# Modulated transformer block with attention, long convolution and gated feed-forward

A Trainium2 kernel in Tile, and a series of changes to it. Each change is traced through the code, then its result is given.

Matrix products run as three F32R matmuls in `mm3`, over a high half copied by Activation and a low half that `sub` writes on DVE or Pool. The generator `filters` prepares the long-convolution spectra and is advanced by `background` between the matmuls of the projections. The feed-forward part runs under `tc.manual_schedule`, which fixes the order of PE, Activation, DVE and Pool to the order of the code. There `seq` lists block products, and `ahead` fetches raw blocks into five `raw` slots of `wp` and prepares their halves some products early; for `p == 8` the low-half subtractions wait in `held` until just before the next `ahead`. Tile places tiles in slots and supplies the semaphores between all engines.

## The inputs

The reference program's inputs, by name, type and shape:

~~~text
x: float32 [1, 1024, 1024]
c: float32 [1, 1024]
ctx: float32 [1, 256, 1024]
c_ctx: float32 [1024]
w_mod: float32 [1, 1024, 6144]
b_mod: float32 [1, 6144]
norm1_w: float32 [1, 1024]
norm2_w: float32 [1, 1024]
w_in: float32 [1, 1024, 5120]
b_in: float32 [1, 5120]
q_norm_w: float32 [1, 128]
k_norm_w: float32 [1, 128]
hy_conv_w: float32 [1, 3, 1536]
hy_conv_b: float32 [1, 1536]
filt_w1: float32 [1, 33, 64]
filt_b1: float32 [1, 64]
filt_w_inner: float32 [1, 2, 64, 64]
filt_b_inner: float32 [1, 2, 64]
filt_freq: float32 [1, 64]
filt_w_out: float32 [1, 64, 2048]
hy_skip: float32 [1, 2, 512]
w_attn_out: float32 [1, 1024, 1024]
w_hy_out: float32 [1, 512, 1024]
w_o: float32 [1, 1024, 1024]
b_o: float32 [1, 1024]
w_up: float32 [1, 1024, 5632]
b_up: float32 [1, 5632]
ffn_conv_w: float32 [1, 3, 5632]
ffn_conv_b: float32 [1, 5632]
w_down: float32 [1, 2816, 1024]
b_down: float32 [1, 1024]
final_norm_w: float32 [1024]
~~~

## The kernel

This version passes the check below. Parts that the changes do not touch are left out, as marked.

~~~python
import math
import numpy as np
import concourse.bass as bass
import concourse.tile as tile
from concourse import mybir
from concourse.masks import make_identity
F32 = mybir.dt.float32
F32R = mybir.dt.float32r
AF = mybir.ActivationFunctionType
ALU = mybir.AluOpType
AX = mybir.AxisListType
PSUM = bass.MemoryType.PSUM
P = 128
D = 1024
L = 1024
LC = 256
KT = 8
NH = 8
HD = 128
NKEY = LC + L
DFF = 2816
NJ = DFF // P
EPS = 1e-6
# ... lines 24 to 26 left out
VCOLS = {}
# ... lines 28 to 32 left out
NV = _n
def cmat(v):
    return np.ascontiguousarray(np.asarray(v).reshape(-1, P).T)
def host_layout(i):
# ... lines 37 to 50 left out
    def chunks(w):
        k, n = w.shape
        return np.ascontiguousarray(
            w.reshape(k // 256, 2, P, n // 256, 256).transpose(3, 0, 2, 1, 4).reshape(n // 256, k // 256, P, 512))
# ... lines 55 to 57 left out
    def streams(v):
        return np.concatenate([v[..., 1024:1536], v[..., 0:512], v[..., 512:1024]], axis=-1)
# ... lines 60 to 67 left out
    def ag(v):
        return np.ascontiguousarray(v.reshape(v.shape[:-1] + (2, NJ, P)).swapaxes(-3, -2).reshape(v.shape))
# ... lines 70 to 108 left out
    cols = np.tile(np.arange(64), L // 64).astype(f)
# ... lines 110 to 141 left out
def build(tc, A, out, stop=99):
    nc = tc.nc
    V, S, G, T, SY = nc.vector, nc.scalar, nc.gpsimd, nc.tensor, nc.sync
    R = lambda t: t.bitcast(F32R)
    B32 = lambda t: t.bitcast(F32)
    ld, st = SY.dma_start, nc.scalar.dma_start
    def sub(out, a, b, eng=V):
        eng.tensor_tensor(out=out, in0=a, in1=b, op=ALU.subtract)
    def tt(out, a, b, op, eng=V):
        eng.tensor_tensor(out=out, in0=a, in1=b, op=op)
    def stt(out, a, s, b, op0=ALU.mult, op1=ALU.add, eng=V):
        eng.scalar_tensor_tensor(out=out, in0=a, scalar=s, in1=b, op0=op0, op1=op1)
    def mm3(o, lh, ll, rh, rl, start, stop, more=False):
        T.matmul(o, lh, rh, start=start, stop=False, skip_group_check=more)
        T.matmul(o, lh, rl, start=False, stop=False, skip_group_check=more)
        last_mm[0] = T.matmul(o, ll, rh, start=False, stop=stop, skip_group_check=more)
# ... lines 158 to 168 left out
    gp = tc.alloc_tile_pool(name="gp", bufs=1, reuse_waits="tile")
    ident = gp.tile([P, P], F32, name="ident")
    make_identity(nc, ident)
    vecs = gp.tile([P, NV], F32, name="vecs")
    ld(out=vecs, in_=A["vecs"])
    one = gp.tile([P, 1], F32, name="one")
    V.memset(one, 1.0)
    ones = gp.tile([P, 1], F32R, name="ones")
    S.copy(out=ones, in_=one)
    epst = gp.tile([P, 1], F32, name="epst")
    V.memset(epst, EPS)
    def vec(name, k=None, n=1):
        o, w = VCOLS[name]
        return vecs[:, o:o + w] if k is None else vecs[:, o + k:o + k + n]
    stat = tc.alloc_tile_pool(name="stat", bufs=3, reuse_waits="tile")
    def rsqrt(ss, n, dim, nm=None):
        v = stat.tile([P, n], F32, name="rs_v", tag=f"rs_v{n}")
        r = stat.tile([P, n], F32, name="rs_r", tag=nm or f"rs_r{n}", bufs=1 if nm else 3)
        u = stat.tile([P, n], F32, name="rs_u", tag=f"rs_u{n}")
# ... lines 188 to 194 left out
    def conv_bias(n, b, w, cb, nm):
        cbias = gp.tile([P, n], F32, name=f"cbias_{nm}")
        edge = gp.tile([P, n, 2], F32, name=f"edge_{nm}")
# ... lines 198 to 213 left out
    pmm = tc.alloc_tile_pool(name="pmm", bufs=2, space=PSUM, reuse_waits="tile")
    ptr = tc.alloc_tile_pool(name="ptr", bufs=1, space=PSUM, reuse_waits="tile")
    pfh = tc.alloc_tile_pool(name="pfh", bufs=1, space=PSUM, reuse_waits="tile")
    pfk = tc.alloc_tile_pool(name="pfk", bufs=2, space=PSUM, reuse_waits="tile")
    tabp = tc.alloc_tile_pool(name="tabp", bufs=1, side="right", reuse_waits="tile")
    tfh = tabp.tile([P, 18, P], F32R, name="tfh")
    tfl = tabp.tile([P, 18, P], F32R, name="tfl")
    fp = tc.alloc_tile_pool(name="fp", bufs=1, side="right", reuse_waits="tile")
    HV = (slice(0, 64), slice(64, 128))
    hms = fp.tile([P, L], F32R, name="hms")
    wo = fp.tile([P, 2, 1024], F32, name="wo")
    fvec = fp.tile([P, 4], F32, name="fvec")
    hm = fp.tile([P, 512], F32, name="hm", tag="X", bufs=2)
    fwi = fp.tile([P, 192], F32, name="fwi", tag="dec0")
    fw1 = fp.tile([33, 64], F32, name="fw1", tag="dec1")
    kz = fp.tile([33, L], F32, name="kz", tag="z")
    wo_raw = fp.tile([P, 2, 1024], F32, name="wo_raw", tag="uv")
# ... lines 231 to 234 left out
    MAGIC = 12582912.0
    PI1 = 6.28125
    PI2 = float(np.float32(2 * math.pi - PI1))
    PIL = 3.1415925
    mlp = {}
    for layer in range(3):
        w = 512 if layer < 2 else L
        g = fp.tile([P, w], F32, name="g", tag="od")
        n = fp.tile([P, w], F32, name="n", tag="ev")
        ps = None
        for h, hv in enumerate(HV):
            if ps is None or layer == 2:
                ps = pfk.tile([P, 512], F32, name="fk", tag="fk")
# ... lines 248 to 263 left out
    hs = fp.tile([P, L], F32, name="hs", tag="z")
# ... lines 265 to 267 left out
    def wo_load():
        ld(out=wo_raw, in_=A["f_wo"].rearrange("p (a b) -> p a b", a=2))
        tt(wo[:, 0], wo_raw[:, 0], wo_raw[:, 1], ALU.add)
        sub(wo[:, 1], wo_raw[:, 0], wo_raw[:, 1])
    def fwd_tab(slot):
        o, n = (0, 4) if slot == 0 else (2 * slot + 2, 2)
        return [(tfh[:, o + k], tfl[:, o + k]) for k in range(n)]
    def dft16(pool, z, nx, neg=False):
        g, plus, minus = (-1, ALU.subtract, ALU.add) if neg else (1, ALU.add, ALU.subtract)
        uv = pool.tile([P, 2, 4, 256], F32, name="uv", tag="uv")
        ev = pool.tile([P, 4, 256], F32, name="ev", tag="ev")
        od = pool.tile([P, 8, 256], F32, name="od", tag="od")
        new = lambda: pool.tile([P, 2, 256], F32, name="X", tag="X", bufs=nx)
        sub(uv[:, 0, 1:4], z[:, 1:4], z[:, 7:4:-1])
        tt(uv[:, 1, 1:4], z[:, 1:4], z[:, 7:4:-1], ALU.add)
        tt(uv[:, 0, 0], z[:, 0], z[:, 4], ALU.add)
        sub(uv[:, 1, 0], z[:, 0], z[:, 4])
        tt(ev[:, 0:2], uv[:, :, 1], uv[:, :, 3], ALU.add)
        ep, em = uv[:, 0, 0], uv[:, 1, 0]
        U, W = uv[:, 0], uv[:, 1]
        stt(od[:, 0], U[:, 2], C2, z[:, 0])
        stt(od[:, 1], U[:, 2], -C2, z[:, 0])
        stt(od[:, 2], W[:, 2], g * C2, z[:, 4], ALU.mult, plus)
        stt(od[:, 3], W[:, 2], g * C2, z[:, 4], ALU.mult, minus)
        tt(ev[:, 2], ep, W[:, 2], ALU.add)
        X = new()
        tt(X[:, 0], ev[:, 2], ev[:, 1], ALU.add)
        sub(X[:, 1], ev[:, 2], ev[:, 1])
        yield 0, X
        X = new()
        sub(X[:, 0], ep, W[:, 2])
        sub(X[:, 1], *((U[:, 3], U[:, 1]) if neg else (U[:, 1], U[:, 3])))
        yield 4, X
        sub(ev[:, 3], W[:, 1], W[:, 3])
        X = new()
        stt(X[:, 0], ev[:, 3], C2, em)
        stt(X[:, 1], ev[:, 0], g * C2, U[:, 2], ALU.mult, plus)
        yield 2, X
        X = new()
        stt(X[:, 0], ev[:, 3], -C2, em)
        stt(X[:, 1], ev[:, 0], g * C2, U[:, 2], ALU.mult, minus)
        yield 6, X
        S.mul(out=od[:, 4:6], in_=uv[:, :, 1], mul=C1)
        S.mul(out=od[:, 6:8], in_=uv[:, :, 1], mul=C3)
        stt(od[:, 4], U[:, 3], C3, od[:, 4])
        stt(od[:, 7], W[:, 3], g * C1, od[:, 7], ALU.mult, plus)
        X = new()
        tt(X[:, 0], od[:, 0], od[:, 4], ALU.add)
        tt(X[:, 1], od[:, 7], od[:, 2], ALU.add)
        yield 1, X
        X = new()
        sub(X[:, 0], od[:, 0], od[:, 4])
        sub(X[:, 1], od[:, 7], od[:, 2])
        yield 7, X
        stt(od[:, 6], U[:, 3], -C1, od[:, 6])
        stt(od[:, 5], W[:, 3], -g * C3, od[:, 5], ALU.mult, plus)
        X = new()
        tt(X[:, 0], od[:, 1], od[:, 6], ALU.add)
        tt(X[:, 1], od[:, 5], od[:, 3], ALU.add)
        yield 3, X
        X = new()
        sub(X[:, 0], od[:, 1], od[:, 6])
        sub(X[:, 1], od[:, 5], od[:, 3])
        yield 5, X
    def split(pool, X, bufs, nm="X", eng=V):
        h = pool.tile([P, 2, 256], F32R, name="Xh", tag=nm + "h", bufs=bufs)
        S.copy(out=h, in_=X)
        l = pool.tile([P, 2, 256], F32R, name="Xl", tag=nm + "l", bufs=bufs)
        sub(l, X, h, eng)
        return h, l
    decs = {}
    def filters():
        for half in range(2):
            for order in range(2):
                for kind in range(2):
                    z = fp.tile([P, 8, 256], F32, name="z", tag="z")
                    c0 = order * 512 + half * 256
                    wh = fp.tile([P, 256], F32R, name="woh", tag="woh")
                    S.copy(out=wh, in_=wo[:, kind, c0:c0 + 256])
                    wl = fp.tile([P, 256], F32R, name="wol", tag="wol")
                    sub(wl, wo[:, kind, c0:c0 + 256], wh)
                    for a2 in range(4):
                        if order == kind == 0:
                            decs[a2] = fp.tile([P, 2, 256], F32, name="dec", tag=f"dec{a2}")
                            ld(out=decs[a2], in_=A["k_dec"][half][:, a2 * 512:a2 * 512 + 512].rearrange(
                                "p (a c) -> p a c", a=2))
                        ps = pfh.tile([P, 2, 256], F32, name="fh", tag="fh")
# ... lines 355 to 359 left out
                    if kind == 0:
                        skip = fp.tile([1, 256], F32, name="skip", tag="ks", bufs=2)
# ... lines 362 to 364 left out
                    def forward(slot, Xh, Xl):
                        tb = fwd_tab(slot)
                        ps = pfk.tile([P, 2, 256], F32, name="fk", tag="fk")
                        if slot == 0:
                            m = (0, 1) if kind == 0 else (2, 3)
                        else:
                            m = (0, 1) if kind == 0 else (1, 0)
                        mm3(ps[:, 0], *tb[m[0]], Xh[:, 0], Xl[:, 0], True, False)
                        mm3(ps[:, 0], *tb[m[1]], Xh[:, 1], Xl[:, 1], False, True)
                        if slot == 0:
                            ks = fp.tile([P, 256], F32, name="ks", tag="ks", bufs=2)
                            S.copy(out=ks, in_=ps[:, 0])
                            if kind == 0:
                                (rh, rl) = tb[2]
                                mm3(ps[0:1, 1], rh[:, 0:1], rl[:, 0:1], Xh[:, 0], Xl[:, 0], True, True)
                                st(out=k_d[order, half, :, 0], in_=ks)
                                kd = fp.tile([P, 256], F32, name="ks", tag="ks", bufs=2)
                                S.copy(out=kd, in_=ps[:, 0])
                                S.copy(out=kd[0:1], in_=ps[0:1, 1])
                                st(out=k_d[order, half, :, 1], in_=kd)
                            else:
                                V.memset(ks[0:1], 0.0)
                                ld(out=k_d[order, half, :, 2], in_=ks)
                        else:
                            ks = fp.tile([P, 256], F32, name="ks", tag="ks", bufs=2)
                            S.copy(out=ks, in_=ps[:, 0])
                            st(out=k_d[order, half, :, 1 + 2 * slot + kind], in_=ks)
                    ahead = []
                    for slot, X in dft16(fp, z, 2, kind == 0):
                        ahead.append((slot, *split(fp, X, 2)))
                        yield
                        if len(ahead) > 1:
                            forward(*ahead.pop(0))
                            yield
                    forward(*ahead.pop(0))
                    yield
    bg = filters()
    def background(n=1):
        for _ in range(n):
            if next(bg, "end") == "end":
                return
    sc = gp.tile([P, KT, 2], F32, name="sc")
    S.activation(out=sc, in_=vec("cc").rearrange("p (k s) -> p k s", s=2), func=AF.Silu)
    xp = tc.alloc_tile_pool(name="xp", bufs=3, side="right", reuse_waits="tile")
    hTh, hTl = {}, {}
    def hT_pool(h):
        pool = tc.alloc_tile_pool(name=f"hp{h}", bufs=1, reuse_waits="tile")
        hTh[h] = pool.tile([P, KT, 512], F32R, name=f"hTh{h}")
        hTl[h] = pool.tile([P, KT, 512], F32R, name=f"hTl{h}")
        return pool
    hps = [hT_pool(0)]
    wp = tc.alloc_tile_pool(name="wp", bufs=1, reuse_waits="tile")
    def raw_tile():
        return wp.tile([P, 512], F32, name="raw", tag="raw", bufs=3)
    def load_w(src, pool=None, eng=V, nraw=3, nhi=6):
        pl = pool or wp
        res = []
        for i in range(len(src) if isinstance(src, list) else src.shape[0]):
            if isinstance(src, list):
                raw = src[i]
            else:
                raw = pl.tile([P, 2, 256], F32, name="raw", tag="raw", bufs=nraw)
                ld(out=raw, in_=src[i].rearrange("p (k c) -> p k c", k=2))
            hi = pl.tile([P, 2, 256], F32R, name="whi", tag="whi", bufs=nhi)
            S.copy(out=hi, in_=raw)
            lo = pl.tile([P, 2, 256], F32R, name="wlo", tag="wlo", bufs=nhi)
            sub(lo, raw, hi, eng)
            for k in range(2):
                res.append((hi[:, k], lo[:, k]))
        return res
    stg = tc.alloc_tile_pool(name="stg", bufs=6, reuse_waits="tile")
    def x_load(src, t, pool):
        xt = pool.tile([P, D], F32, name="xt", tag="xt")
        ld(out=xt, in_=src[t * P:(t + 1) * P])
        return xt
    def norm_stat(xs, c0, nm):
        ss = stat.tile([P, 2], F32, name="ss", tag="ss2")
# ... lines 442 to 452 left out
    mp = tc.alloc_tile_pool(name="mp", bufs=1, reuse_waits="tile")
    WMB, CTXK, BG0 = 5, 5, 4
    TABK = {3: (0,), 4: (1, 2), 5: (3, 4)}
    BGK, WOK = {5: 4}, 1
    rows = [pmm.tile([P, L], F32, name="mm", tag="mm") for _ in range(2)]
    for k in range(KT):
        for n in range(2):
            if n and k < 4:
                wm = stg.tile([P, 1024], F32, name="wm", tag="xt")
            else:
                wm = mp.tile([P, 1024], F32, name="wm", tag="wm", bufs=WMB)
# ... lines 464 to 483 left out
    mrow = [mp.tile([2, 1024], F32, name="mrow", tag="wm", bufs=WMB) for n in range(2)]
# ... lines 485 to 487 left out
    pm = ptr.tile([P, 512], F32, name="tr", tag="tr")
# ... lines 489 to 494 left out
    mod1 = gp.tile([P, 16, 2], F32, name="mod1")
# ... lines 496 to 501 left out
    hfp = tc.alloc_tile_pool(name="hfp", bufs=4, side="right", reuse_waits="tile")
    def norm_in(xs, r, s, c0, late=False):
# ... lines 504 to 506 left out
        for c0_ in range(0, KT, 2):
            if late:
                ps = ptr.tile([P, 2, 256], F32, name="tr", tag="tr")
            elif c0_ % 4 == 0:
                ps = pmm.tile([P, 4, 256], F32, name="mm", tag="mm")
            n = ps.shape[1]
            hf = hfp.tile([P, 2, 256], F32, name="hf", tag="hf")
# ... lines 514 to 525 left out
    def qk_pool(n):
        pool = tc.alloc_tile_pool(name="qk", bufs=1, side="right", reuse_waits="tile")
        qkn = pool.tile([P, n, P], F32, name="qkn")
# ... lines 529 to 531 left out
    def brow_load(pool, ci):
        b = pool.tile([P, 256], F32, name="brow", tag="brow", bufs=nbrow[0])
        ld(out=b, in_=A["b_qkv"][ci].partition_broadcast(P))
        return b
    def proj_tok(pool, w, cols, kind, ci, br, qkn, tabs, key0, tok0, nb, bgn=0):
        ps = pmm.tile([P, 4, 256], F32, name="mm", tag="mm")
# ... lines 538 to 545 left out
        def norm_rope(j):
            qr = pool.tile([P, 2, 2, P], F32, name="qr", tag="qr", bufs=nb)
# ... lines 548 to 553 left out
            ss = stat.tile([P, 4], F32, name="ss", tag="ss4")
            A_ = pool.tile([P, 2, 2, P], F32, name="ropeA", tag="A", bufs=nb)
# ... lines 556 to 564 left out
            else:
                t0 = tok0 // P + j
                B_ = pool.tile([P, 2, 2, P], F32, name="ropeB", tag="B")
# ... lines 568 to 572 left out
        def transposed(j, A_):
            tp = ptr.tile([P, 2, 2, P], F32, name="tr", tag="tr")
# ... lines 575 to 578 left out
            sh = pool.tile([P, 2, 256], F32, name="sth", tag="sth", bufs=nb)
# ... lines 580 to 602 left out
    xq = tc.alloc_tile_pool(name="xq", bufs=1, side="right", reuse_waits="tile")
# ... lines 604 to 616 left out
    hyp = tc.alloc_tile_pool(name="hyp", bufs=2, side="right", reuse_waits="tile")
    bcol = lambda m: vec("bg", m)
    def proj_ch(w, m2, bgn=0, hs=(0, 1), ps=None):
        ps = pmm.tile([P, L], F32, name="mm", tag="mm") if ps is None else ps
        for h in hs:
            cs = slice(512 * h, 512 * h + 512)
            for k in range(KT):
                hi, lo = w[k]
                mm3(ps[:, cs], hi[:, m2 * P:m2 * P + P], lo[:, m2 * P:m2 * P + P], hTh[h][:, k], hTl[h][:, k],
                    k == 0, k == KT - 1)
                if k % 4 == 3:
                    background(bgn)
        return ps
    def other_tables():
# ... lines 631 to 633 left out
        for src, dst, n in inv_r:
            raw = hyp.tile([P, 512], F32, name="traw", tag="traw", bufs=1)[:, 0:n * P]
            ld(out=raw, in_=src)
            hi = hyp.tile([P, 512], F32R, name="thi", tag="thi", bufs=1)[:, 0:n * P]
            S.copy(out=hi, in_=raw)
            lo = hyp.tile([P, 512], F32R, name="tlo", tag="tlo", bufs=1)[:, 0:n * P]
            sub(lo, raw, hi)
            st(out=dst[:, 0], in_=B32(hi).rearrange("p (a b) -> p a b", b=P))
            ld(out=dst[:, 1], in_=B32(lo).rearrange("p (a b) -> p a b", b=P))
            yield
    tabs = other_tables()
    PACE = (4, 2, 3, 2, 3, 3)
    TABM = range(2, 12)
    hyq = []
    hy_st = {}
    def hy_post(m, ps):
        if m % 2 == 0:
            hy_st[m // 2] = hyp.tile([P, 8, 256], F32, name="hst", tag="hst", bufs=1)
        hs = hy_st[m // 2]
        u = hyp.tile([P, L], F32, name="u", tag="u")
        conv = dwconv(u, ps, vec("hyw"), 12, m, *hyc)
        def tail():
            for a4 in range(2):
                tp = ptr.tile([P, 4, P], F32, name="tr", tag="tr")
# ... lines 658 to 686 left out
    cp = tc.alloc_tile_pool(name="cp", bufs=1, reuse_waits="tile")
    pz = tc.alloc_tile_pool(name="pz", bufs=2, space=PSUM, reuse_waits="tile")
    pv = tc.alloc_tile_pool(name="pv", bufs=1, space=PSUM, reuse_waits="tile")
    ptr = tc.alloc_tile_pool(name="ptr2", bufs=1, space=PSUM, reuse_waits="tile")
    class ZBlocks:
        def __init__(self, Vt):
            self.b = Vt.rearrange("p s k c -> p (s k) c")
# ... lines 694 to 702 left out
    def zio(Vt):
        b = Vt.rearrange("p s k c -> p (s k) c")
        return ((slice(0, 5, 4), b[:, 0:2]), (slice(1, 4), b[:, 10:16:2]), (slice(5, 8), b[:, 11:16:2]))
    def idft16(Vt, z, gate, after=None):
        sd = cp.tile([P, 8, 256], F32, name="sd", tag="od")
# ... lines 708 to 713 left out
        t = cp.tile([P, 8, 256], F32, name="t", tag="uv")
# ... lines 715 to 729 left out
        al = cp.tile([P, 4, 256], F32, name="al", tag="ev")
# ... lines 731 to 751 left out
        for k, (src, dst) in enumerate(((slice(0, 5, 4), z.b[:, 0:2]), (slice(1, 3), z.b[:, 10:13:2]),
                                        (slice(3, 6, 2), z.b[:, 14:10:-3]), (slice(6, 8), z.b[:, 13:16:2]))):
            tag, nb = ("X", 3) if k < 3 else ("ka", 1)
            gt = cp.tile([P, 2, 256], F32, name="gt", tag=tag, bufs=nb)
# ... lines 756 to 758 left out
    def longconv():
        Vt = cp.tile([P, 8, 2, 256], F32, name="Vt", tag="Vt")
        z = zview(Vt)
        first = Vt[:, 1:5].rearrange("p s k c -> p (s k) c")
        def load_v(half):
            for g in range(2):
                ld(out=first[:, 4 * g:4 * g + 4], in_=hy_d[0, half, :, 4 * g:4 * g + 4])
        load_v(0)
        for half in range(2):
            for order in range(2):
                X_, Z_, Y_, K_ = {}, {}, {}, {}
                def tables(slot, which):
                    nm = 4 if slot == 0 else 3
                    t_ = cp.tile([P, 2, 4, P], F32R, name=which, tag=which, bufs=2)
# ... lines 773 to 776 left out
                def forward(slot):
                    tb = tables(slot, "ft")
                    kt = cp.tile([P, 2, 256], F32, name="kt", tag="kt", bufs=2)
                    if slot == 0:
                        ld(out=kt, in_=k_d[order, half, :, 0:2])
                        k2 = cp.tile([P, 1, 256], F32, name="k2", tag="k2")
                        ld(out=k2, in_=k_d[order, half, :, 2:3])
                    else:
                        ld(out=kt, in_=k_d[order, half, :, 1 + 2 * slot:3 + 2 * slot])
                        k2 = kt[:, 1:2]
                    K_[slot] = kt, k2
                    zp = pz.tile([P, 2, 256], F32, name="zp", tag="zp")
                    m = (0, 1, 2, 3) if slot == 0 else (0, 2, 1, 0)
                    Xh, Xl = X_.pop(slot)
                    for j in range(2):
                        for k in range(2):
                            mm3(zp[:, j], *tb[m[2 * j + k]], Xh[:, k], Xl[:, k], k == 0, k == 1)
                    Z_[slot] = zp
                def product(slot):
                    zp, (kt, k2) = Z_.pop(slot), K_.pop(slot)
                    a_ = cp.tile([P, 2, 256], F32, name="ka", tag="ka")
                    Y = cp.tile([P, 2, 256], F32, name="X", tag="X", bufs=3)
# ... lines 799 to 806 left out
                def inverse(slot):
                    tv = tables(slot, "it")
                    Yh, Yl = Y_.pop(slot)
                    vp = pv.tile([P, 2, 256], F32, name="vp", tag="vp")
# ... lines 811 to 834 left out
    def rope_tables(which):
        tabs = []
        for k in range(2):
            t_ = qk.tile([P, 8, P], F32, name="rope", tag=f"rope{k}")
            ld(out=t_, in_=A["k_rope"][k].rearrange("p (t d) -> p t d", t=8))
            tt(t_, t_, qkn[:, which:which + 1, :].to_broadcast([P, 8, P]), ALU.mult)
            tabs.append(t_)
        return tabs
    sgpool = [cp, 2]
    def gate_chunk(ci, behind=(0, 0)):
        w = load_w(A["w_in"][12 + ci])
        for m2 in range(2):
            m = 2 * ci + m2
            ps = proj_ch(w, m2, 2, (0,))
            ps = proj_ch(w, m2, 2 - 2 * m2, (1,), ps)
            for h in range(2):
                sg = sgpool[0].tile([P, 512], F32, name="sg", tag="sg", bufs=sgpool[1])
                S.activation(out=sg, in_=ps[:, 512 * h:512 * h + 512], func=AF.Identity, bias=bcol(12 + m))
                (ld if ci > 6 else st)(out=sg_d[m, :, 512 * h:512 * h + 512], in_=sg)
            drain()
            for _ in range(behind[m2]):
                item.score()
    steps = []
    def drain(n=100):
        while steps and n:
            steps.pop(0)()
            n -= 1
    def qkv_chunk(ci, tabs):
        w = load_w(A["w_in"][ci])
        br = brow_load(qk, ci)
        for g in range(2):
# ... lines 866 to 881 left out
    kq = tc.alloc_tile_pool(name="kq", bufs=1, side="right", reuse_waits="tile")
    pte = tc.alloc_tile_pool(name="pte", bufs=4, side="right", reuse_waits="tile")
    ap = tc.alloc_tile_pool(name="ap", bufs=1, side="right", reuse_waits="tile")
    pS = tc.alloc_tile_pool(name="pS0", bufs=4, space=PSUM, reuse_waits="tile")
    vv = [ap.tile([P, 10, 256], F32R, name=f"v{k}") for k in range(2)]
    def parts(dst, src, stage, eng=V):
        ld(out=stage, in_=src)
        S.copy(out=dst[0], in_=stage)
        sub(dst[1], stage, dst[0], eng)
    def load_q(h, stage, eng=G):
        q = [kq.tile([P, L], F32R, name="qT", tag=f"qT{k}", bufs=2) for k in range(2)]
        parts(q, qT_d[h // 2][h % 2], stage, eng)
        return q
    def pt_tile(odd=1):
        return (ap if odd else pte).tile([P, NKEY], F32, name="Pt", tag="Pt", bufs=4)
    q = load_q(0, pt_tile()[:, 0:L], V)
    kT = [[kq.tile([P, NKEY], F32R, name=f"kT{g}{k}") for k in range(2)] for g in range(2)]
    parts(kT[0], kT_d[0], pt_tile())
    for i in range(2):
        parts([v[:, 5 * i:5 * i + 5] for v in vv], v_d[:, 5 * i:5 * i + 5],
              pt_tile().rearrange("p (k d) -> p k d", d=256))
    parts(kT[1], kT_d[1], pt_tile())
    KS = ((1024, 256), (0, 512), (512, 512))
    def scores(q, g, qt, sm, Pt):
        mx = stat.tile([P, 4], F32, name="mx", tag="mx")
        qs = slice(qt * P, qt * P + P)
        sps = []
        for j, (o, n) in enumerate(KS):
            s = pS.tile([P, 512], F32, name="s", tag="s")
            mm3(s[:, :n], q[0][:, qs], q[1][:, qs], kT[g][0][:, o:o + n], kT[g][1][:, o:o + n], True, True)
            V.tensor_reduce(out=mx[:, j:j + 1], in_=s[:, :n], axis=AX.X, op=ALU.max)
            sps.append(s)
        V.tensor_reduce(out=mx[:, 3:4], in_=mx[:, 0:3], axis=AX.X, op=ALU.max)
        V.tensor_scalar(out=mx[:, 3:4], in0=mx[:, 3:4], scalar1=-1.0, scalar2=None, op0=ALU.mult)
        for j, (o, n) in enumerate(KS):
            S.activation(out=Pt[:, o:o + n], in_=sps[j][:, :n], func=AF.Exp, bias=mx[:, 3:4],
                         accum_out=sm[:, j:j + 1])
    rd_d = tc.dram_tile([16, 4, P], F32, name="rd_d")
    class Item:
        def __init__(self, n, q):
            self.n, self.q, self.h, self.hf = n, q, n // 2, n % 2
            self.Pt = []
            self.sm = stat.tile([P, 4, 4], F32, name="sm", tag="sm")
        def score(self):
# ... lines 926 to 928 left out
            if i == 3:
                rc = stat.tile([P, 4], F32, name="rc", tag="rc")
# ... lines 931 to 933 left out
    sgpool[:] = tc.alloc_tile_pool(name="sg7", bufs=1, side="right", reuse_waits="tile"), 4
# ... lines 935 to 939 left out
    op = tc.alloc_tile_pool(name="op", bufs=1, reuse_waits="tile")
    oTh = op.tile([P, NH, L], F32R, name="oTh")
    oTl = op.tile([P, NH, L], F32R, name="oTl")
    sgp = tc.alloc_tile_pool(name="sgp", bufs=3, reuse_waits="tile")
    zts = []
    ap2 = tc.alloc_tile_pool(name="ap2", bufs=1, reuse_waits="tile")
    pS = tc.alloc_tile_pool(name="pS", bufs=5, space=PSUM, reuse_waits="tile")
    pT = tc.alloc_tile_pool(name="pT", bufs=2, space=PSUM, reuse_waits="tile")
    pO = tc.alloc_tile_pool(name="pO", bufs=1, space=PSUM, reuse_waits="tile")
    def finish(n, ou):
        os = slice(512 * (n % 2), 512 * (n % 2) + 512)
        rb = ap2.tile([P, 512], F32, name="rb", tag="rb", bufs=1)
# ... lines 952 to 955 left out
    ZT = [(half, a4) for a4 in range(2) for half in range(2)]
    def z_load(half, a4):
        zt = sgp.tile([P, 4, 256], F32, name="zt", tag="sg")
        ld(out=zt, in_=z_d[half][:, 4 * a4:4 * a4 + 4])
        return zt
    KH = NJ // 2
    ws_d = tc.dram_tile([4, KH, P, 512], F32, name="ws_d")
    wds = []
    def weights_load(k):
        wds[:] = [sgp.tile([P, 2, 512], F32, name="wd", tag="sg") for _ in range(2)]
        for i, (n_, k_) in enumerate(((0, k), (1, k), (1, KH + k), (0, KH + k))):
            ld(out=wds[i // 2][:, i % 2], in_=A["w_down"][n_, k_])
# ... lines 968 to 977 left out
    for n in range(16):
        cur, g = item.Pt, item.h // 4
        nxt = None
        if n < 15:
            if (n + 1) % 2 == 0:
                q = load_q((n + 1) // 2, sgp.tile([P, L], F32, name="qf", tag="th", bufs=2))
            nxt = Item(n + 1, q)
        o_ps = pO.tile([P, 512], F32, name="o", tag="o")
        pend = []
        def av(kt, th, tl):
            mm3(o_ps, vv[0][:, kt, g * P:g * P + P], vv[1][:, kt, g * P:g * P + P], th, tl, kt == 0, kt == 9)
        for kt in range(10):
            tp = pT.tile([P, 512], F32, name="tp", tag="tp")
            for i in range(4):
                T.transpose(tp[:, i * P:i * P + P], cur[i][:, kt * P:kt * P + P], ident)
            th = ap2.tile([P, 512], F32R, name="PTh", tag="PTh", bufs=4)
            S.copy(out=th, in_=tp)
            tl = ap2.tile([P, 512], F32R, name="PTl", tag="PTl", bufs=4)
# ... lines 996 to 1009 left out
        ou = ap2.tile([P, 512], F32, name="ou", tag="ou", bufs=2)
# ... lines 1011 to 1013 left out
        if n == 12:
            zts = [z_load(*i) for i in ZT[:3]]
            raw_hy = sgp.tile([P, 2, 2, 256], F32, name="raw_hy", tag="th", bufs=2)
# ... lines 1017 to 1021 left out
    wp = tc.alloc_tile_pool(name="wp2", bufs=1, side="right", reuse_waits="tile")
    mp = tc.alloc_tile_pool(name="mp2", bufs=1, reuse_waits="tile")
    zp_ = tc.alloc_tile_pool(name="hyT", bufs=1, side="right", reuse_waits="tile")
    ptr = tc.alloc_tile_pool(name="ptr2", bufs=2, space=PSUM, reuse_waits="tile")
    pmm = tc.alloc_tile_pool(name="pmm2", bufs=3, space=PSUM, reuse_waits="tile")
    sums = []
    def row_out():
        j, n, acc = sums.pop()
        ps = ptr.tile([P, 512], F32, name="tr", tag="tr")
        ah = mp.tile([P, 512], F32R, name="ah", tag="ah", bufs=1)
        S.copy(out=ah, in_=acc)
        al = mp.tile([P, 512], F32R, name="al", tag="al", bufs=1)
# ... lines 1034 to 1037 left out
        row = mp.tile([1, 512], F32, name="row", tag="row", bufs=2)
# ... lines 1039 to 1041 left out
    def mod2():
        for j in (2, 0, 1, 3):
            for n in range(2):
                acc = mp.tile([P, 512], F32, name="acc", tag="acc", bufs=2)
                for k in range(KT):
                    raw = mp.tile([P, 512], F32, name="wm", tag="wm", bufs=3)
# ... lines 1048 to 1059 left out
    zp2 = tc.alloc_tile_pool(name="hyT2", bufs=1, side="right", reuse_waits="tile")
    hyh = [zp_.tile([P, 4, 512], F32R, name=f"hyh{h}") for h in range(2)]
    hyl = [z.tile([P, 4, 512], F32R, name="hyl") for z in (zp_, zp2)]
    def z_tile(j):
        half, a4 = ZT[j]
        zt = zts[j] if j < 3 else z_load(half, a4)
        for c2 in range(2):
            c = 2 * half + c2
            tp = ptr.tile([P, 512], F32, name="tr", tag="tr")
# ... lines 1069 to 1072 left out
    def branch(w, m2, kt, rh, rl, hs=(0, 1), ps=None):
        ps = pmm.tile([P, L], F32, name="mm", tag="mm") if ps is None else ps
# ... lines 1075 to 1081 left out
    for ci in range(4):
# ... lines 1083 to 1089 left out
        for m2 in range(2):
            m = 2 * ci + m2
            ps = branch(w, m2, 4, hyh, hyl, (1,), first[m2]) if ci == 0 else branch(w, m2, 4, hyh, hyl)
            sg = sgp.tile([P, L], F32, name="sg", tag="sg")
# ... lines 1094 to 1100 left out
    mh = tc.alloc_tile_pool(name="mh", bufs=1, side="right", reuse_waits="tile")
    def half_pair(h):
        return [mh.tile([P, KT, 512], F32R, name=f"m{h}{k}", tag=f"m{h}{k}") for k in "hl"]
    mix = [half_pair(0), half_pair(1)]
    for ci in range(4):
        w = load_w(A["w_attn"][ci], wp, nraw=5)
        for m2 in range(2):
            m = 2 * ci + m2
            ps = branch(w, m2, 8, *[[o[:, :, 512 * h:512 * h + 512] for h in range(2)] for o in (oTh, oTl)])
            sg = sgp.tile([P, L], F32, name="sg", tag="sg")
            ld(out=sg, in_=sg_d[m])
            S.activation(out=sg, in_=sg, func=AF.Sigmoid)
            th = sgp.tile([P, L], F32, name="th", tag="th", bufs=2)
# ... lines 1114 to 1128 left out
    yp1 = tc.alloc_tile_pool(name="yp1", bufs=1, reuse_waits="tile")
    hf0p = tc.alloc_tile_pool(name="hf0p", bufs=1, reuse_waits="tile")
    yp0 = tc.alloc_tile_pool(name="yp0", bufs=1, reuse_waits="tile")
    Yh = [pl.tile([P, 4, D], F32, name="Yt") for pl in (yp0, yp1)]
    Yt = [Yh[t // 4][:, t % 4] for t in range(8)]
    xo = tc.alloc_tile_pool(name="xo", bufs=1, reuse_waits="tile")
    mp = tc.alloc_tile_pool(name="mp3", bufs=1, reuse_waits="tile")
    pmm.release()
    ptr.release()
    pw = tc.alloc_tile_pool(name="pw", bufs=6, space=PSUM, reuse_waits="tile")
    ptr = tc.alloc_tile_pool(name="ptr3", bufs=2, space=PSUM, reuse_waits="tile")
    def brow(src, pool, bufs=2):
        t_ = pool.tile([P, D], F32, name="brow", tag="brow", bufs=bufs)
        ld(out=t_, in_=src.partition_broadcast(P))
        return t_
    def half_block(src, wide=None):
        raw = wp.tile([P, 512], F32, name="raw", tag="raw", bufs=5)
        ld(out=raw, in_=src)
        return raw
    def halves_of(raw, eng=V):
        hi = wp.tile([P, 512], F32R, name="whi", tag="whi", bufs=6)
        S.copy(out=hi, in_=raw)
        lo = wp.tile([P, 512], F32R, name="wlo", tag="wlo", bufs=6)
# ... lines 1152 to 1170 left out
    def wo_part(half, n, behind):
        cs = slice(512 * n, 512 * n + 512)
        mhi, mlo = mix[half]
        pss = [pw.tile([P, 512], F32, name="w", tag="w") for _ in range(4)]
        def step(i, k):
            mm3(pss[i], mhi[:, k, i * P:i * P + P], mlo[:, k, i * P:i * P + P], *wo_get(half, n, k),
                k == 0, k == KT - 1)
        for ks in ((0, 1), (2,), (3,), (4,), (5,), (6, 7)):
            for k in ks:
                wo_get(half, n, k)
            for i in range(4):
                for k in ks:
                    step(i, k)
                if 7 in ks:
                    t = 4 * half + i
                    tm = xo.tile([P, 512], F32, name="tm", tag="tm", bufs=2)
# ... lines 1187 to 1190 left out
                    else:
                        if i == 0:
                            ss[half] = stat.tile([P, 4], F32, name="ss", tag="ss4")
                        junk = xo.tile([P, D], F32, name="junk", tag="junk", bufs=1)
# ... lines 1195 to 1201 left out
    mod2v = gp.tile([P, 2, 8], F32, name="mod2v")
    ld(out=mod2v, in_=m2_d[0:2].rearrange("j (m p) -> p j m", p=P))
    stt(mod2v[:, 0], mod2v[:, 0], 1.0, vec("norm2"), ALU.add, ALU.mult)
    def norm2_rows(half):
        r = rsqrt(ss[half], 4, D)
        for i in range(4):
            y = Yt[4 * half + i]
            V.tensor_scalar(out=y, in0=y, scalar1=r[:, i:i + 1], scalar2=None, op0=ALU.mult)
    def h2_tile(half, c, tp, hf, eng):
        for i in range(4):
            T.transpose(tp[:, i * P:i * P + P], Yt[4 * half + i][:, c * P:c * P + P], ident)
# ... lines 1213 to 1215 left out
        else:
            V.tensor_scalar(out=hf, in0=tp, scalar1=a_, scalar2=b_, op0=ALU.mult, op1=ALU.add)
    def to_parts(dst, src, eng=V):
        S.copy(out=dst[0], in_=src)
        sub(dst[1], src, dst[0], eng)
    hf0 = hf0p.tile([P, KT, 512], F32, name="hf0")
    B1 = []
    def first_rows():
        norm2_rows(0)
        B1.extend(half_pair(0))
    def first_tile(c):
        h2_tile(0, c, ptr.tile([P, 512], F32, name="tr", tag="tr"), hf0[:, c], S if c % 2 else V)
        to_parts([b_[:, c] for b_ in B1], hf0[:, c])
# ... lines 1229 to 1235 left out
    mt = tc.alloc_tile_pool(name="mt", bufs=1, side="right", reuse_waits="tile")
    T2, T3, T4 = [[mt.tile([P, 4, 512], F32R, name=f"T{n}{k}") for k in "hl"] for n in (2, 3, 4)]
    cpool = tc.alloc_tile_pool(name="cpool", bufs=1, side="right", reuse_waits="tile")
    tmp = tc.alloc_tile_pool(name="tmp", bufs=1, reuse_waits="tile")
    pa = tc.alloc_tile_pool(name="pa", bufs=4, space=PSUM, reuse_waits="tile")
    fw_ = None
    ET = mybir.EngineType
    fixed = tc.manual_schedule(engines={ET.PE, ET.Activation, ET.DVE, ET.Pool})
    fixed.__enter__()
    def second_tiles(c, late):
        hf = [tmp.tile([P, 512], F32, name="hf1", tag=f"hf1{k}", bufs=1) for k in range(2)]
        for k, eng in ((0, S), (1, V)):
            h2_tile(1, c + 4 * k, pa.tile([P, 512], F32, name="b", tag="b"), hf[k], eng)
        new = lambda: tmp.tile([P, 512], F32, name="t", tag="t", bufs=3)
# ... lines 1250 to 1259 left out
    AHEAD = 4
# ... lines 1261 to 1263 left out
    for j in range(NJ):
        more = j + AHEAD < NJ
        early = {18: [(), (8, 0), (8, 1)], 19: [(8, 2), (8, 3)], 20: [(8, 4)], 21: [(8, 5)]}.get(j, [])
        seq += [(6, j), (7, j)] + [(1, j + AHEAD)] * more + early[:1] + [(5, j), (4, j)] + [(2, j + AHEAD)] * more + early[1:] + [(3, j)]
    seq += [(9, 4), (9, 5)]
    seq = [s for s in seq if s]
    prods = [s for s in seq if s[0] != "T"]
    raws, sums_, wts, early, held = {}, {}, {}, {}, []
    X = [None] * 4
    A11, A21, A22, A12 = range(4)
    def fetch(p, j):
        if p == 9 or p == 8 and j < 4:
            raws[p, j] = half_block(act_d[0, j]), half_block(A["w_down"][0, j])
        for b_ in {1: (A11,), 2: (A12,), 6: (A21, A22, A11), 3: (A12,)}.get(p, ()):
            raws[p, j, b_] = half_block(A["w_up"][j, b_])
    def prepare(p, j):
        new = lambda: cpool.tile([P, 512], F32, name="wsum", tag="wsum", bufs=3)
        src = None
        if p >= 8:
# ... lines 1283 to 1286 left out
            else:
                parts_ = [[wp.tile([P, 512], F32R, name=t_, tag=t_, bufs=6) for t_ in ("whi", "wlo")] for n in range(2)]
            early[j] = [*parts_[0], *parts_[1]]
            r_ = raws.pop((p, j))
            for d, src in zip(parts_, r_):
                S.copy(out=d[0], in_=src)
            def lows():
                for d, src in zip(parts_, r_):
                    sub(d[1], src, d[0])
            return (lambda: held.append(lows)) if p == 8 else lows
        if p == 6:
            r21, r22, r11 = (raws[6, j, b_] for b_ in (A21, A22, A11))
            s1, s2, s3 = new(), new(), new()
            tt(s1, r21, r22, ALU.add)
            sub(s2, s1, r11)
            sub(s3, r11, r21)
            sums_[j] = s1, s2, s3
            src = s2
        elif p == 7:
            src = sums_[j][2]
        elif p == 5:
            src = sums_[j][0]
        elif p == 4:
            src = raws.pop((6, j, A22))
        elif p == 3:
            src = fw_.tile([P, 512], F32, name="wsum4", tag="wsum4", bufs=1)
            sub(src, raws.pop((3, j, A12)), sums_.pop(j)[1])
        else:
            src = raws.pop((p, j, A11 if p == 1 else A12))
        hi = wp.tile([P, 512], F32R, name="whi", tag="whi", bufs=6)
        S.copy(out=hi, in_=src)
        lo = wp.tile([P, 512], F32R, name="wlo", tag="wlo", bufs=6)
        wts[p, j] = hi, lo
        return lambda: sub(lo, src, hi)
    done_f = done_p = 0
    def fetch_to(i):
        nonlocal done_f
        while done_f < min(len(prods), i):
            fetch(*prods[done_f])
            done_f += 1
    def ahead(i):
        nonlocal done_p
        fetch_to(i + 3)
        low = []
        while done_p < min(len(prods), i):
            low.append(prepare(*prods[done_p]))
            done_p += 1
        return low
    def reach(n):
        c = 0
        while n < len(prods) and c < LA:
            c += prods[n][0] != 8
            n += 1
        return n
    cw, (cbias, edge) = vec("fw"), ffc
    def conv(c, m, tag):
        u = fw_.tile([P, L], F32, name=tag, tag=tag, bufs=2)
# ... lines 1344 to 1350 left out
    LOW, HIGH = slice(0, 512), slice(512, 1024)
    def down_mm(ps, i, k, parts_, start, stop, more=False):
        ah, al, bh, bl = parts_
        mm3(ps, ah[:, i * P:i * P + P], al[:, i * P:i * P + P], bh, bl, start, stop, more)
    def product(p, j):
        if p >= 8:
            for i, ks in {(8, 0): ((0, (0,)),), (8, 1): ((0, (1,)),), (8, 2): ((0, (2,)), (1, (0, 1, 2))),
                          (8, 3): ((0, (3,)), (1, (3,))), (8, 4): ((2, (0, 1, 2, 3)),),
                          (8, 5): ((3, (0, 1, 2, 3)),)}.get((p, j), [(i, (j,)) for i in range(4)]):
                for k in ks:
                    if k == 0:
                        X[i] = pa.tile([P, 512], F32, name="b1", tag="b1")
# ... lines 1363 to 1367 left out
        if key == p:
            banks[key, j] = pa.tile([P, 512], F32, name="b1" if p == 1 else "b", tag="b1" if p == 1 else "b")
# ... lines 1370 to 1374 left out
    def behind(p, j):
        if p >= 8:
            return
        ps = banks[{2: 1, 4: 7, 3: 5}.get(p, p), j]
        if p == 1:
            cp1[j] = cpool.tile([P, 512], F32, name="c1", tag="c1", bufs=4)
            S.copy(out=cp1[j], in_=ps)
        elif p == 6:
            u2 = fw_.tile([P, 512], F32, name="u2", tag="u2", bufs=2)
            tt(u2, cp1.pop(j), ps, ALU.add)
            ca, cg = (fw_.tile([P, L], F32, name=n, tag=n, bufs=2) for n in ("ca", "cg"))
            S.copy(out=ca[:, LOW], in_=banks[1, j])
            st_[j] = ca, cg, u2
        elif p == 7:
            u3 = fw_.tile([P, 512], F32, name="u3", tag="u3", bufs=2)
            tt(u3, st_[j][2], ps, ALU.add)
            st_[j] += (u3,)
        elif p == 5:
            tt(st_[j][1][:, HIGH], st_[j][3], ps, ALU.add)
        elif p == 4:
            cg = st_[j][1]
            tt(cg[:, LOW], st_[j][2], ps, ALU.add)
            ug, taps = conv(cg, 2 * j + 1, "ug")
            st_[j] += (ug,)
            later(1, taps)
        elif p == 3:
            ca, _, u2, _, ug = st_.pop(j)
            tt(ca[:, HIGH], u2, ps, ALU.add)
            ua, taps = conv(ca, 2 * j, "ua")
            later(1, taps)
            later(2, lambda: S.activation(out=ua, in_=ua, func=AF.Gelu_apprx_tanh))
            later(3, lambda: tt(ug, ua, ug, ALU.mult))
            def store():
                for h in range(2):
                    ld(out=act_d[h, j], in_=ug[:, 512 * h:512 * h + 512])
            later(3, store)
# ... lines 1411 to 1418 left out
    LA = 4
    for f in ahead(3):
        f()
    norm2_rows(1)
    n_ = 0
    for s in seq:
# ... lines 1425 to 1427 left out
        if s == (6, 0):
            for pl in (tmp, hf0p, yp1):
                pl.release()
            fw_ = tc.alloc_tile_pool(name="fw_", bufs=1, reuse_waits="tile")
# ... lines 1432 to 1436 left out
        while held:
            held.pop(0)()
        low = ahead(reach(n_))
        if s[0] == 9:
            continue
# ... lines 1442 to 1453 left out
    dp = tc.alloc_tile_pool(name="dp", bufs=1, side="right", reuse_waits="tile")
    units = [(0, 1), (2, 3), (4, 5), (6, 7), (8, 9), (10,)]
    NU = len(units)
    big = lambda tag, n: dp.tile([P, 2, 512], F32, name=tag, tag=tag, bufs=n)
    part_tiles = lambda: [dp.tile([P, 2, 512], F32R, name=t_, tag=t_, bufs=4) for t_ in ("ah", "al", "bh", "bl")]
# ... lines 1459 to 1519 left out
    def gate(t, c, src):
        cs = (LOW, HIGH)[c]
        tt(src, src, rowt["g2"][:, cs], ALU.mult)
        tt(yt[t][:, cs], yt[t][:, cs], src, ALU.add)
    def y_load(t):
        yt[t] = new_f().rearrange("p a b -> p (a b)")
        ld(out=yt[t], in_=y_d[t])
    def y_bias(t):
        tt(yt[t], yt[t], rowt["bd"], ALU.add)
    half_tm = lambda: ep.tile([P, 512], F32, name="tm", tag="tm", bufs=4)
    def square(t, c):
        S.activation(out=half_tm(), in_=yt[t][:, (LOW, HIGH)[c]], func=AF.Square,
                     accum_out=s2[t // 4][:, t % 4, c:c + 1])
# ... lines 1533 to 1540 left out
    Y = [None] * 4
# ... lines 1542 to 1553 left out
    ep = tc.alloc_tile_pool(name="ep", bufs=1, reuse_waits="tile")
    s2 = [ep.tile([P, 4, 2], F32, name="s2", tag="s2", bufs=2) for _ in range(2)]
    e_tile = lambda nm: ep.tile([P, 512], F32, name=nm, tag=nm, bufs=4)
    new_banks = lambda: [pa.tile([P, 512], F32, name="b", tag="b") for _ in range(4)]
# ... lines 1558 to 1564 left out
        def mms(s_, i):
            for n, k in enumerate(units[steps[s_][1]]):
                down_mm(bank[i], i, k, [x[:, n] for x in parts[s_]], new and n == 0, k == KH - 1, p in (6, 3, 7, 4))
# ... lines 1568 to 1629 left out
def kernel(**inputs):
# ... lines 1631 to 1634 left out
    aps = {n: nc.dram_tensor(n, a.shape, F32, kind="ExternalInput").ap() for n, a in arrays.items()}
    out = nc.dram_tensor("out", (L, D), F32, kind="ExternalOutput").ap()
# ... lines 1637 to 1641 left out
~~~

## The check

Each version is built for the chip and then run in the instruction-level simulator with its race detector on. The run must end, and the outputs must be finite and agree with the reference within bounds. A version can fail by a data race (a PSUM bank conflict among them), a semaphore race, a deadlock, NaN or inf, wrong values, a read of memory that it has not written, or a refusal by the build. The simulator fills memory that was never written with NaN and refuses most reads of bytes that still belong to an earlier tile. Tile gives a tile its slot at its first write; tiles of one tag take their slots in the order in which the code first writes them, while other ready work may be reordered; a deadlock over slots is found when the kernel is built.

## Change 1, to the kernel above

~~~diff
--- before.py
+++ after.py
@@ -391,7 +391,7 @@
                             st(out=k_d[order, half, :, 1 + 2 * slot + kind], in_=ks)
                     ahead = []
                     for slot, X in dft16(fp, z, 2, kind == 0):
-                        ahead.append((slot, *split(fp, X, 2)))
+                        ahead.append((slot, *split(fp, X, 2, "X", G if slot in (5, 7) else V)))
                         yield
                         if len(ahead) > 1:
                             forward(*ahead.pop(0))
@@ -405,6 +405,9 @@
                 return
     sc = gp.tile([P, KT, 2], F32, name="sc")
     S.activation(out=sc, in_=vec("cc").rearrange("p (k s) -> p k s", s=2), func=AF.Silu)
+    sc4 = gp.tile([P, KT, 4], F32R, name="sc4")
+    V.tensor_copy(out=sc4[:, :, 0:2], in_=sc)
+    sub(sc4[:, :, 2:4], sc, sc4[:, :, 0:2])
     xp = tc.alloc_tile_pool(name="xp", bufs=3, side="right", reuse_waits="tile")
     hTh, hTl = {}, {}
     def hT_pool(h):
@@ -416,7 +419,7 @@
     wp = tc.alloc_tile_pool(name="wp", bufs=1, reuse_waits="tile")
     def raw_tile():
         return wp.tile([P, 512], F32, name="raw", tag="raw", bufs=3)
-    def load_w(src, pool=None, eng=V, nraw=3, nhi=6):
+    def load_w(src, pool=None, eng=G, nraw=3, nhi=6):
         pl = pool or wp
         res = []
         for i in range(len(src) if isinstance(src, list) else src.shape[0]):
@@ -1268,7 +1271,7 @@
     seq += [(9, 4), (9, 5)]
     seq = [s for s in seq if s]
     prods = [s for s in seq if s[0] != "T"]
-    raws, sums_, wts, early, held = {}, {}, {}, {}, []
+    raws, sums_, wts, early = {}, {}, {}, {}
     X = [None] * 4
     A11, A21, A22, A12 = range(4)
     def fetch(p, j):
@@ -1293,7 +1296,7 @@
             def lows():
                 for d, src in zip(parts_, r_):
                     sub(d[1], src, d[0])
-            return (lambda: held.append(lows)) if p == 8 else lows
+            return lows
         if p == 6:
             r21, r22, r11 = (raws[6, j, b_] for b_ in (A21, A22, A11))
             s1, s2, s3 = new(), new(), new()
@@ -1434,8 +1437,6 @@
         first = s[0] == 7 and s[1] + AHEAD >= NJ
         if first:
             behind(*s)
-        while held:
-            held.pop(0)()
         low = ahead(reach(n_))
         if s[0] == 9:
             continue
~~~

The change moves the low-half subtractions of `load_w` where no `eng` is passed, and of `split` in `filters` for slots 5 and 7, to Pool, adds the tile `sc4`, and drops `held` so that `prepare` returns `lows` itself, not a function that appends it to `held`. Two things are to be checked: whether the Pool subtractions touch only SBUF tiles that are still live, and whether the earlier `lows` leave a fixed DVE order that can complete.

In the `split` calls of `filters`, `X`, `h` and `l` come from `fp`; in `load_w`, `hi` and `lo` come from `pl`, and `raw` from `pl` or, for a list, from tiles made earlier, as `raw_hy` in `sgp`. These pools are SBUF, and the Trainium skill's PSUM page keeps GpSimd out of PSUM. Each `sub` is written right after the `S.copy` of the same source and before the next tile of its tag; a tile's release depends on all its accessors, Pool's among them. In `sc4`, columns 0:2 are written before `sub` reads them. Every operand is written and live.

`reach` stops after four products other than 8. With `n_` at (7, 18), one `ahead` prepares (8, 0), (8, 1) and (3, 18), whose raws fill 2 + 2 + 1 = 5 slots. The next `ahead` prepares (6, 19), putting `tt(s1, r21, r22, ALU.add)` on DVE.

`lows` now lies in `low`, called before `low` is rebound, so both pairs' subtractions stand ahead of that `tt`. They need loaded raws and earlier Activation copies, and no block of (6, 19). Their four slots return, the three loads for (6, 19) fit, and `product(8, 0)` follows later with its low halves written.

Verdict: it passes the check.

Result: the version passed the check.

## Change 2, to the kernel above

~~~diff
--- before.py
+++ after.py
@@ -637,7 +637,7 @@
             hi = hyp.tile([P, 512], F32R, name="thi", tag="thi", bufs=1)[:, 0:n * P]
             S.copy(out=hi, in_=raw)
             lo = hyp.tile([P, 512], F32R, name="tlo", tag="tlo", bufs=1)[:, 0:n * P]
-            sub(lo, raw, hi)
+            sub(lo, raw, hi, G)
             st(out=dst[:, 0], in_=B32(hi).rearrange("p (a b) -> p a b", b=P))
             ld(out=dst[:, 1], in_=B32(lo).rearrange("p (a b) -> p a b", b=P))
             yield
@@ -845,8 +845,7 @@
         w = load_w(A["w_in"][12 + ci])
         for m2 in range(2):
             m = 2 * ci + m2
-            ps = proj_ch(w, m2, 2, (0,))
-            ps = proj_ch(w, m2, 2 - 2 * m2, (1,), ps)
+            ps = proj_ch(w, m2, 2)
             for h in range(2):
                 sg = sgpool[0].tile([P, 512], F32, name="sg", tag="sg", bufs=sgpool[1])
                 S.activation(out=sg, in_=ps[:, 512 * h:512 * h + 512], func=AF.Identity, bias=bcol(12 + m))
@@ -899,8 +898,8 @@
     parts(kT[0], kT_d[0], pt_tile())
     for i in range(2):
         parts([v[:, 5 * i:5 * i + 5] for v in vv], v_d[:, 5 * i:5 * i + 5],
-              pt_tile().rearrange("p (k d) -> p k d", d=256))
-    parts(kT[1], kT_d[1], pt_tile())
+              pt_tile().rearrange("p (k d) -> p k d", d=256), G)
+    parts(kT[1], kT_d[1], pt_tile(), G)
     KS = ((1024, 256), (0, 512), (512, 512))
     def scores(q, g, qt, sm, Pt):
         mx = stat.tile([P, 4], F32, name="mx", tag="mx")
@@ -1268,7 +1267,7 @@
     seq += [(9, 4), (9, 5)]
     seq = [s for s in seq if s]
     prods = [s for s in seq if s[0] != "T"]
-    raws, sums_, wts, early, held = {}, {}, {}, {}, []
+    raws, sums_, wts, early = {}, {}, {}, {}
     X = [None] * 4
     A11, A21, A22, A12 = range(4)
     def fetch(p, j):
@@ -1293,7 +1292,7 @@
             def lows():
                 for d, src in zip(parts_, r_):
                     sub(d[1], src, d[0])
-            return (lambda: held.append(lows)) if p == 8 else lows
+            return lows
         if p == 6:
             r21, r22, r11 = (raws[6, j, b_] for b_ in (A21, A22, A11))
             s1, s2, s3 = new(), new(), new()
@@ -1434,8 +1433,6 @@
         first = s[0] == 7 and s[1] + AHEAD >= NJ
         if first:
             behind(*s)
-        while held:
-            held.pop(0)()
         low = ahead(reach(n_))
         if s[0] == 9:
             continue
~~~

The change gives Pool the subtractions in `other_tables` and in the later `parts` calls, merges the two `proj_ch` calls of `gate_chunk` into one, and removes `held`, so `prepare` returns `lows` directly. Two things are to be checked: whether `longconv` may be advanced by `background(2)` at every point `proj_ch` now calls it, and whether the subtractions in `lows` have a place in the fixed order that every engine can reach.

`proj_ch` calls `background(bgn)` at k = 3 and k = 7 of each half, so the merged call advances the generator 4 × 2 = 8 units. For m2 = 1 the second half used to pass 0; four units now come earlier. A generator issues its instructions in its own order wherever it is resumed, and `next(bg, "end")` makes a spent one return. `longconv` fills `pz` and `pv`, while each 512-column half of `ps` is one bank of `pmm`. The Trainium skill's PSUM page confines the clearing by `first_mm` to its own bank, so a resume inside a chain leaves the sum intact. The new Pool subtractions use only `hyp`, `ap` and `kq` tiles, all SBUF.

With `n_` at (7, 18), `ahead` prepares (8, 0), (8, 1) and (3, 18), which hold 2 + 2 + 1 of five `raw` slots. Their `lows` are in `low`, called before the next `ahead`. That next call prepares (6, 19), whose `tt(s1, r21, r22, ALU.add)` therefore follows them on DVE. Each subtraction waits for a raw already loaded and a copy earlier on Activation, not for a block of (6, 19), so the slots return and every engine advances.

Verdict: it passes the check.

Result: the version passed the check.

## Change 3, to the kernel above

~~~diff
--- before.py
+++ after.py
@@ -1268,7 +1268,7 @@
     seq += [(9, 4), (9, 5)]
     seq = [s for s in seq if s]
     prods = [s for s in seq if s[0] != "T"]
-    raws, sums_, wts, early, held = {}, {}, {}, {}, []
+    raws, sums_, wts, early = {}, {}, {}, {}
     X = [None] * 4
     A11, A21, A22, A12 = range(4)
     def fetch(p, j):
@@ -1293,7 +1293,7 @@
             def lows():
                 for d, src in zip(parts_, r_):
                     sub(d[1], src, d[0])
-            return (lambda: held.append(lows)) if p == 8 else lows
+            return lows
         if p == 6:
             r21, r22, r11 = (raws[6, j, b_] for b_ in (A21, A22, A11))
             s1, s2, s3 = new(), new(), new()
@@ -1434,8 +1434,6 @@
         first = s[0] == 7 and s[1] + AHEAD >= NJ
         if first:
             behind(*s)
-        while held:
-            held.pop(0)()
         low = ahead(reach(n_))
         if s[0] == 9:
             continue
~~~

The change removes the list `held` and its drain loop, so that for `p == 8`, as for `p == 9`, `prepare` returns `lows` itself and the subtractions are issued wherever the loop calls the entries of `low`. Two things are to be checked: whether each low half in `early[j]` is written before `down_mm` reads it, and whether the manual DVE order stays free of a circular wait with PE and Activation.

`early[j]` gets its high halves from `S.copy` in `prepare` and its low halves from `lows`. `low` is rebound by every `low = ahead(reach(n_))`, and it carries the `lambda: sub(lo, src, hi)` of the other products too, so its entries are called in the step that prepared them. `reach` counts four products other than 8: (8, 0) is prepared with `n_` at (7, 18), three entries of `prods` before its own. The subtraction is thus in the code before `down_mm`, and Tile makes PE wait for it.

That same `ahead` prepares (8, 0), (8, 1) and (3, 18), whose raws are 2 + 2 + 1 = 5, all the slots of `raw`. The three loads for (6, 19) come next, and their first DVE reader, `tt(s1, r21, r22, ALU.add)`, belongs to the following `ahead`. Both `lows` stand before it on DVE.

Each of their subtractions needs a raw that is already loaded and a copy that Activation has earlier in its order; neither needs a block of (6, 19). The four slots come free, the three loads proceed, and no wait turns back on itself.

Verdict: it passes the check.

Result: the version passed the check.
